# A change to a kernel

A Trainium2 kernel in raw Bass for eight cores. Each change is traced through the code before it is run; then its result is given, and at the end why.

## The inputs

From the reference program:

~~~python
D_MODEL = 1024
BATCH = 8
SEQ = 4096
DEPTH = 1
GLA_HEADS = 4
GLA_DK = 128
GLA_DV = 256
GLA_QK_W = GLA_HEADS * GLA_DK
GLA_V_W = GLA_HEADS * GLA_DV
GATE_RANK = 16
GATE_NORM = 16.0
CHUNK = 64
CONV_W = 1024
CONV_WIDTH = 3
MIX_W = GLA_V_W + CONV_W
SPLITS = [GLA_QK_W, GLA_QK_W, GLA_V_W, GLA_V_W, GATE_RANK, GATE_RANK,
          CONV_W, CONV_W, CONV_W, CONV_W]
IN_W = sum(SPLITS)
EPS = 1e-6
def setup_inputs(seed: int = 0) -> dict:
    key = jax.random.key(seed)
    ks = jax.random.split(key, 14)
    nrm = lambda k_, shp, sc: jax.random.normal(k_, shp, jnp.float32) * sc
    return {
        "x": nrm(ks[0], (BATCH, SEQ, D_MODEL), 1.0),
        "norm_g": 1.0 + nrm(ks[1], (DEPTH, D_MODEL), 0.02),
        "w_in": nrm(ks[2], (DEPTH, D_MODEL, IN_W), D_MODEL ** -0.5),
        "w_gk_f": nrm(ks[3], (DEPTH, GATE_RANK, GLA_QK_W), GATE_RANK ** -0.5),
        "b_gk_f": nrm(ks[4], (DEPTH, GLA_QK_W), 0.1),
        "w_gk_b": nrm(ks[5], (DEPTH, GATE_RANK, GLA_QK_W), GATE_RANK ** -0.5),
        "b_gk_b": nrm(ks[6], (DEPTH, GLA_QK_W), 0.1),
        "gla_norm_g": 1.0 + nrm(ks[7], (DEPTH, GLA_DV), 0.02),
        "conv_w": nrm(ks[8], (DEPTH, CONV_WIDTH, CONV_W), CONV_WIDTH ** -0.5),
        "conv_b": nrm(ks[9], (DEPTH, CONV_W), 0.02),
        "w_out": nrm(ks[10], (DEPTH, MIX_W, D_MODEL), MIX_W ** -0.5),
        "final_g": 1.0 + nrm(ks[11], (D_MODEL,), 0.02),
    }
~~~

## The kernel

This version passes the check below. Parts that the changes do not touch are left out, as marked.

~~~python
import numpy as np
from contextlib import ExitStack
import concourse.bass as bass
import concourse.mybir as mybir
from concourse.bass_utils import run_bass_kernel_spmd
F32 = mybir.dt.float32
BF16 = mybir.dt.bfloat16
I16 = mybir.dt.int16
AF = mybir.ActivationFunctionType
ALU = mybir.AluOpType
D = 1024
KC = 8
NH = 4
IN_W = 7200
EPS = 1e-6
OQ, OK_, OV, OZA, OLR, OB, OC, OH, OZC = 0, 512, 1024, 2048, 3072, 3104, 4128, 5152, 6176
QSCALE = 128.0 ** -0.5
CONV_OFF = (OH, OC, OZC, OB)
NCOL = 50
CONV_BANK = (2, 3, 0, 1)
SCALE_AT = (18, 19, 21, 22, 24, 25, 27, 28)
def build(S=4096):
    NT = S // 128
    NG = S // 512
    UNITS = KC * NG
    U_END = (2 * NG, 4 * NG, 6 * NG, 8 * NG)
    nc = bass.Bass("TRN2", target_bir_lowering=False, dynamic_dma_scratch_size=8192)
    x_d = nc.dram_tensor("x", [S, D], F32, kind="ExternalInput").ap()
    cols_d = nc.dram_tensor("cols", [128, NCOL], F32, kind="ExternalInput").ap()
    w_cv_d = nc.dram_tensor("w_cv", [KC, 128, 4, KC * 128], F32, kind="ExternalInput").ap()
    w_hd_d = nc.dram_tensor("w_hd", [NH, 128, KC, 768], F32, kind="ExternalInput").ap()
    w_lr_d = nc.dram_tensor("w_lr", [128, KC * 32], F32, kind="ExternalInput").ap()
    w_gk_f_d = nc.dram_tensor("w_gk_f", [16, 512], F32, kind="ExternalInput").ap()
    w_gk_b_d = nc.dram_tensor("w_gk_b", [16, 512], F32, kind="ExternalInput").ap()
    w_out_d = nc.dram_tensor("w_out", [2048, D], F32, kind="ExternalInput").ap()
    final_g_d = nc.dram_tensor("final_g", [D], F32, kind="ExternalInput").ap()
    out_d = nc.dram_tensor("out", [S, D], F32, kind="ExternalOutput").ap()
    yT_d = nc.dram_tensor("yT_scratch", [16, 128, S], BF16, kind="Internal").ap()
    wos_d = nc.dram_tensor("wos_scratch", [128, 8, D], BF16, kind="Internal").ap()
    t2_d = nc.dram_tensor("t2_scratch", [NH, NG, 128, 1024], F32, kind="Internal").ap()
    w_out_v = w_out_d.rearrange("(c p) d -> p c d", p=128)
    yT_v = yT_d.rearrange("c p s -> p c s")
    def unit_at(i):
        if i < 2 * NG:
            return i % 2, i // 2
        return i // NG, i % NG
    def unit_of(c, g):
        return 2 * g + c if c < 2 else c * NG + g
    def unit_before(i):
        return i - (2 if i < 2 * NG else 1)
    def summed_with(i):
        g = unit_at(i)[1]
        return ([unit_before(i)] if g else []) + ([i] if g == NG - 1 else [])
    sum_order = [j for i in range(UNITS) for j in summed_with(i)]
    sum_no = {j: k for k, j in enumerate(sum_order)}
# ... lines 56 to 67 left out
    def number(bank, key):
        fills[bank] += 1
        fill_no[key] = (bank, fills[bank])
    def first_part(h, n):
        lo, hi = 4 * U_END[h], 4 * U_END[h + 1]
        if n < 0:
            return lo
        return min(hi, lo + 2 + n * (hi - lo - 2) // (NT - 1))
# ... lines 76 to 117 left out
    with ExitStack() as st:
        def sb(name, shape, dt, stack=st, side=None):
            return stack.enter_context(nc.sbuf_tensor(name, shape, dt, side=side))
        def sem(name):
            return st.enter_context(nc.semaphore(name))
        ps = st.enter_context(nc.psum_tensor("ps", [128, 8, 512], F32))
        psh = ps.bitcast(BF16)
        ident = sb("ident", [128, 128], BF16, side="right")
# ... lines 126 to 128 left out
        gcol, gngc, bgk = cols[:, 0:8], cols[:, 8:10], cols[:, 10:18]
        cw, cb = cols[:, 18:42], cols[:, 42:50]
# ... lines 131 to 137 left out
        junk_o = sb("junk_o", [128, 256], BF16, side="right")
        T = [sb("T%d" % i, [128, 256], F32, side="right") for i in range(2)]
        with ExitStack() as p1:
            gexp = sb("gexp", [128, KC, 128], F32, p1, "right")
            junk_x = sb("junk_x", [128, D], BF16, p1, "right")
            xt = [sb("xt%d" % i, [128, D], F32, p1, "right") for i in range(6)]
            xn = [sb("xn%d" % i, [128, D], BF16, p1, "right") for i in range(4)]
# ... lines 145 to 164 left out
        t2r = [sb("t2r%d" % i, [128, 4, 256], F32) for i in range(2)]
# ... lines 166 to 168 left out
        with ExitStack() as pr:
            sp = sb("sp", [128, 2, 512], F32, pr)
            cum = sb("cum", [128, 2, 512], F32, pr)
            E = sb("E", [128, 2, 512], F32, pr)
# ... lines 173 to 179 left out
            yc = [sb("yc%d" % i, [128, 512], BF16, pf) for i in range(2)]
            sf = [sb("sf%d" % i, [128, 256], BF16, pf) for i in range(4)]
            ytok = [sb("ytok%d" % i, [128, 256], BF16, pf) for i in range(4)]
        with ExitStack() as py:
            y3 = sb("y3", [128, 2, S], BF16, py)
        wob = r4[1].bitcast(BF16)
        def wo_at(c):
            return (4, 0, 12, 8)[c // 4] + c % 4
        full_s = [sem("bank%d_filled" % b) for b in range(8)]
        free_s = [sem("bank%d_evacuated" % b) for b in range(8)]
        s_cst, s_ld, s_wg, s_wlr = sem("const_set"), sem("const_loaded"), sem("wg_loaded"), sem("wlr_loaded")
        s_nb, s_gexp = sem("nbias_done"), sem("gexp_done")
        s_x = [sem("x_loaded%d" % i) for i in range(6)]
        s_ss, s_ln, s_rstd = sem("sumsq_done"), sem("ln_done"), sem("rstd_done")
        s_xa, s_xd = sem("xn_left_done"), sem("xn_right_done")
        s_wc = [[sem("wc%d_%d_loaded" % (i, j)) for j in range(4)] for i in range(2)]
        s_whd = sem("whd_loaded")
        s_sgz, s_halo = sem("sgz_steps"), sem("halo_done")
        s_ta, s_tb, s_tc, s_yc = sem("tap1_done"), sem("tap0_done"), sem("tap2_done"), sem("yc_done")
# ... lines 199 to 212 left out
        s_out = [sem("out_stored%d" % i) for i in range(3)]
        def full(key):
            bank, no = fill_no[key]
            return full_s[bank], no
        def free(key):
            bank, no = fill_no[key]
            return free_s[bank], no
        def stat_cols(i):
            o = 4 * (i % 16)
            return stat[:, o:o + 1], stat[:, o + 1:o + 2], stat[:, o + 2:o + 3]
        def tile_cols(t):
            o = 4 * (t % 4)
            return stat_t[:, o:o + 1], stat_t[:, o + 1:o + 2], stat_t[:, o + 2:o + 3]
        def odd_states(h, n):
            return h * (NT // 2 - 1) + (NT - 1 - n) // 2 + 1
        def group_of(r):
            return NG - 1 - r % NG
        with nc.Block() as block:
            @block.tensor
            def _(e):
                def before(key):
                    bank, no = fill_no[key]
                    if no > 1:
                        e.wait_ge(free_s[bank], no - 1)
                    return bank
                def conv_part(p):
                    i, part = divmod(p, 4)
                    c, g = unit_at(i)
                    b = before(("conv", p))
                    if g == 0:
                        e.wait_ge(s_wc[c % 2][part], 16 * (c // 2 + 1))
                    if c == 0 and part == 0:
                        e.wait_ge(*free(("x", 4 * g + 2)))
                        e.wait_ge(*free(("x", 4 * g + 3)))
                    for k in range(KC):
                        ins = e.matmul(ps[:, b, :], lhsT=wc[c % 2][:, part, k, :], rhs=hT[:, g, k, :],
                                       start=(k == 0), stop=(k == KC - 1))
                    ins.then_inc(full_s[b], 1)
                def lowrank(g):
                    b = before(("lr", g))
                    if g == 0:
                        e.wait_ge(s_wlr, 16)
                    e.wait_ge(*free(("x", 4 * g + 2)))
                    e.wait_ge(*free(("x", 4 * g + 3)))
                    for k in range(KC):
                        ins = e.matmul(ps[0:32, b, :], lhsT=wlr[:, k, :], rhs=hT[:, g, k, :], start=(k == 0), stop=(k == KC - 1))
                    ins.then_inc(full_s[b], 1)
                e.wait_ge(s_cst, 2)
                for t in range(NT):
                    if t >= 4:
                        if t % 4 == 0:
                            lowrank(t // 4 - 1)
                        conv_part(2 * (t - 4))
                    b = before(("x", t))
                    e.wait_ge(s_xd, t + 1)
                    if t >= 4:
                        e.wait_ge(s_xa, t - 3)
                    for c in range(KC):
                        ins = e.transpose(psh[:, b, c * 128:(c + 1) * 128], xn[t % 4][:, c * 128:(c + 1) * 128], ident[:])
                    ins.then_inc(full_s[b], 1)
                    if t >= 4:
                        conv_part(2 * (t - 4) + 1)
                lowrank(NG - 1)
                for p in range(2 * (NT - 4), 2 * NT):
                    conv_part(p)
# ... lines 278 to 288 left out
                    def q_proj(r):
                        b = before(("q", r))
                        if r % NG == 0:
                            e.wait_ge(s_whd, 16 * KC * (h + 1))
                        for k in range(KC):
                            ins = e.matmul(ps[:, b, :], lhsT=whd[:, k, 0:128], rhs=hT[:, group_of(r), k, :], start=(k == 0), stop=(k == KC - 1))
                        ins.then_inc(full_s[b], 1)
                    def k_proj(r):
                        b = before(("k", r))
                        for k in range(KC):
                            ins = e.matmul(ps[:, b, :], lhsT=whd[:, k, 128:256], rhs=hT[:, group_of(r), k, :], start=(k == 0), stop=(k == KC - 1))
                        ins.then_inc(full_s[b], 1)
# ... lines 301 to 383 left out
                    def fwd_product(n):
                        b = before(("S", h * NT + n))
                        if n == 0:
                            e.wait_ge(*free(("vz_lo", h * NG + NG - 1)))
                        e.matmul(ps[:, b, 0:256], lhsT=ktokf[:, n, :], rhs=v[:, n, :], start=True, stop=True).then_inc(full_s[b], 1)
# ... lines 389 to 435 left out
                EARLY = list(range(8, 16)) + list(range(6))
                LATE = [6, 7]
                def out_late(t, half):
                    e.wait_ge(*free(("Y", 16 * (NH - 1) + t // 2)))
                    out_mm(t, half, LATE)
# ... lines 441 to 461 left out
            def _(e):
                def rms_rstd(i, src, n_elems, junk_ap):
                    ss, lnv, rstd = stat_cols(i)
                    e.activation(out=junk_ap, in_=src, func=AF.Square, accum_out=ss).then_inc(s_ss, 1)
                    e.wait_ge(s_ss, i + 1)
                    e.activation(out=lnv, in_=ss, func=AF.Ln, bias=EPS, scale=1.0 / n_elems).then_inc(s_ln, 1)
                    e.wait_ge(s_ln, i + 1)
                    e.activation(out=rstd, in_=lnv, func=AF.Exp, scale=-0.5).then_inc(s_rstd, 1)
                def conv_part(p):
                    i, part = divmod(p, 4)
                    if part == 0:
                        e.wait_ge(*full(("conv", p)))
                        if i >= 2:
                            e.wait_ge(*free(("conv", 4 * (i - 2) + 1)))
                        e.activation(out=hcs[i % 2][:], in_=ps[:, CONV_BANK[0], :], func=AF.Copy).then_inc(free_s[CONV_BANK[0]], 1)
                    elif part == 2:
                        s = sgz[i % 3]
                        e.wait_ge(*full(("conv", p)))
                        if i >= 3:
                            e.wait_ge(s_yc, sum_no[i - 3] + 1)
                        e.activation(out=s[:], in_=ps[:, CONV_BANK[2], :], func=AF.Exp, scale=-1.0).then_inc(s_sgz, 1)
                        e.wait_ge(s_sgz, 3 * i + 1)
                        e.activation(out=s[:], in_=s[:], func=AF.Ln, bias=1.0, scale=1.0).then_inc(s_sgz, 1)
                        e.wait_ge(s_sgz, 3 * i + 2)
                        e.activation(out=s[:], in_=s[:], func=AF.Exp, scale=-1.0).then_inc(s_sgz, 1)
                def lr_evac(g):
                    e.wait_ge(*full(("lr", g)))
                    e.activation(out=lrT[:, g * 512:(g + 1) * 512], in_=ps[0:32, 6, :], func=AF.Copy).then_inc(free_s[6], 1)
                for t in range(NT):
                    e.wait_ge(s_x[t % 6], 16 * (t // 6 + 1))
                    rms_rstd(t, xt[t % 6][:], D, junk_x[:])
                    if t >= 4:
                        e.wait_ge(*full(("x", t - 4)))
                        e.wait_ge(s_rstd, t + 1)
                        e.activation(out=xn[t % 4][:, 0:512], in_=xt[t % 6][:, 0:512], func=AF.Copy, scale=stat_cols(t)[2]).then_inc(s_xa, 1)
                    if t >= 6:
                        if t % 4 == 2:
                            lr_evac(t // 4 - 1)
                        conv_part(2 * (t - 6))
                        conv_part(2 * (t - 6) + 1)
                for p in range(2 * (NT - 6), 2 * (NT - 4)):
                    conv_part(p)
                lr_evac(NG - 1)
                for p in range(2 * (NT - 4), 2 * NT):
                    conv_part(p)
                e.wait_ge(s_nb, 1)
                def gate_sp(r):
                    h = r // NG
                    e.wait_ge(*full(("gkf", r)))
                    if r % NG == 0:
                        e.wait_ge(*free(("conv", 4 * (U_END[h] - 1) + 1)))
                    if r:
                        e.wait_ge(s_cum, 2 * r)
                    e.activation(out=sp[:, 0, :], in_=ps[:, 0, :], func=AF.Exp, bias=nbias[:, h:h + 1], scale=-1.0).then_inc(free_s[0], 1)
                    e.wait_ge(*full(("gkb", r)))
                    e.activation(out=sp[:, 1, :], in_=ps[:, 1, :], func=AF.Exp, bias=nbias[:, 4 + h:5 + h], scale=-1.0).then_inc(free_s[1], 1)
                    e.wait_ge(*free(("gkf", r)))
                    e.wait_ge(*free(("gkb", r)))
                    e.activation(out=sp[:], in_=sp[:], func=AF.Ln, bias=1.0, scale=1.0).then_inc(s_sp, 1)
                def decays(r):
                    h = r // NG
# ... lines 523 to 544 left out
                def score_copy(which, r):
                    n = 4 * group_of(r) + (2 if which == "A1" else 0)
                    e.wait_ge(*full((which, r)))
                    e.activation(out=attm[:, n:n + 2, :], in_=ps[:, 1, 0:256].rearrange("p (j t) -> p j t", j=2), func=AF.Copy).then_inc(s_att, 1)
                def out_rstd(i):
                    e.wait_ge(*full(("O", i)))
                    rms_rstd(NT + i, ps[:, 4 + i % 2, 0:256], 256, junk_o[:])
# ... lines 552 to 586 left out
                def tile_rstd(t):
                    for half in range(2):
                        e.wait_ge(*free(("out", 2 * t + half)))
                    ss, lnv, rstd = tile_cols(t)
                    e.activation(out=junk_r[:], in_=r4[t % 3][:], func=AF.Square, accum_out=ss).then_inc(s_tss, 1)
                    e.wait_ge(s_tss, t + 1)
                    e.activation(out=lnv, in_=ss, func=AF.Ln, bias=EPS, scale=1.0 / D).then_inc(s_tln, 1)
                    e.wait_ge(s_tln, t + 1)
                    e.activation(out=rstd, in_=lnv, func=AF.Exp, scale=-0.5).then_inc(s_trstd, 1)
                hb = (NH - 1) * NT
                for n in range(5):
# ... lines 598 to 609 left out
            def _(e):
                def conv_part(p):
                    i, part = divmod(p, 4)
                    b = CONV_BANK[part]
                    s = sgz[i % 3]
                    if part:
                        e.wait_ge(*full(("conv", p)))
                    if part == 1:
                        e.wait_ge(*free(("conv", p - 1)))
                        if i >= 3:
                            e.wait_ge(s_tc, sum_no[i - 3] + 1)
                        e.tensor_tensor(out=u[i % 3][:, 1:513], in0=ps[:, b, :], in1=hcs[i % 2][:], op=ALU.mult).then_inc(free_s[b], 1)
                    elif part == 2:
                        e.wait_ge(s_sgz, 3 * i + 3)
                        e.tensor_tensor(out=s[:], in0=ps[:, b, :], in1=s[:], op=ALU.mult).then_inc(free_s[b], 1)
                    elif part == 3:
                        e.wait_ge(*free(("conv", p - 1)))
                        e.tensor_tensor(out=s[:], in0=ps[:, b, :], in1=s[:], op=ALU.mult).then_inc(free_s[b], 1)
                        for j in summed_with(i):
                            conv_taps(j)
                def conv_taps(i):
                    c, no = unit_at(i)[0], sum_no[i]
                    w, t = u[i % 3], t1[no % 2]
                    e.wait_ge(s_ta, no + 1)
                    e.wait_ge(s_halo, halo_no[i])
                    e.scalar_tensor_tensor(out=t[:], in0=w[:, 0:512], scalar=cw[:, c:c + 1], in1=t[:],
                                           op0=ALU.mult, op1=ALU.add).then_inc(s_tb, 1)
                    e.wait_ge(s_tb, no + 1)
                    e.scalar_tensor_tensor(out=t[:], in0=w[:, 2:514], scalar=cw[:, 16 + c:17 + c], in1=t[:],
                                           op0=ALU.mult, op1=ALU.add).then_inc(s_tc, 1)
                e.wait_ge(s_ld, 16)
                e.tensor_scalar(out=nbias[:], in0=bgk, scalar1=-1.0, scalar2=None, op0=ALU.mult).then_inc(s_nb, 1)
                e.wait_ge(s_cst, 3)
                for c in range(KC):
                    e.tensor_scalar(out=gexp[:, c, :], in0=gexp[:, c, :], scalar1=gcol[:, c:c + 1], scalar2=None,
                                    op0=ALU.mult).then_inc(s_gexp, 1)
                e.wait_ge(s_gexp, KC)
                def x_evac(t):
                    e.wait_ge(*full(("x", t)))
                    e.tensor_tensor(out=hT[:, t // 4, :, (t % 4) * 128:(t % 4 + 1) * 128],
                                    in0=psh[:, 4 + t % 2, :].rearrange("p (c t) -> p c t", c=KC),
                                    in1=gexp[:], op=ALU.mult).then_inc(free_s[4 + t % 2], 1)
                for t in range(NT + 2):
                    if t < NT:
                        if t >= 4:
                            e.wait_ge(*full(("x", t - 4)))
                        e.wait_ge(s_rstd, t + 1)
                        left = 512 if t >= 4 else 0
                        e.tensor_scalar(out=xn[t % 4][:, left:D], in0=xt[t % 6][:, left:D], scalar1=stat_cols(t)[2], scalar2=None,
                                        op0=ALU.mult).then_inc(s_xd, 1)
                    if t >= 2:
                        x_evac(t - 2)
                    if t >= 6:
                        conv_part(2 * (t - 6))
                        conv_part(2 * (t - 6) + 1)
                for p in range(2 * (NT - 4), 2 * NT):
                    conv_part(p)
                def scans(r):
                    e.wait_ge(s_sp, r + 1)
                    if r % NG == 0:
                        e.wait_ge(s_tc, U_END[r // NG])
                    if r:
                        e.wait_ge(s_Ei, r)
                    e.tensor_tensor_scan(out=cum[:, 0, :], data0=rm[:], data1=sp[:, 0, :], initial=0.0,
                                         op0=ALU.mult, op1=ALU.add).then_inc(s_cum, 1)
                    e.tensor_tensor_scan(out=cum[:, 1, ::-1], data0=rm[:], data1=sp[:, 1, ::-1], initial=0.0,
                                         op0=ALU.mult, op1=ALU.add).then_inc(s_cum, 1)
                def q_decays(r):
                    tok = slice(group_of(r) * 512, (group_of(r) + 1) * 512)
                    e.wait_ge(*full(("q", r)))
                    e.wait_ge(s_E, r + 1)
                    e.scalar_tensor_tensor(out=qf[:, tok], in0=ps[:, 2, :], scalar=QSCALE, in1=E[:, 0, :], op0=ALU.mult, op1=ALU.mult)
                    e.scalar_tensor_tensor(out=qb[:, tok], in0=ps[:, 2, :], scalar=QSCALE, in1=E[:, 1, :],
                                           op0=ALU.mult, op1=ALU.mult).then_inc(free_s[2], 1)
                def k_decays(r):
                    e.wait_ge(*full(("k", r)))
                    e.wait_ge(s_Ei, r + 1)
                    e.tensor_tensor(out=kf[:], in0=ps[:, 3, :], in1=Ei[:, 0, :], op=ALU.mult)
                    e.tensor_tensor(out=kb[:], in0=ps[:, 3, :], in1=Ei[:, 1, :], op=ALU.mult).then_inc(free_s[3], 1)
                def key_copies(r):
                    g = group_of(r)
                    e.wait_ge(*full(("T", r)))
                    e.tensor_copy(out=ktokb[:], in_=psh[:, 0, 0:512].rearrange("p (j d) -> p j d", j=4))
                    e.tensor_copy(out=ktokf[:, 4 * g:4 * g + 4, :],
                                  in_=psh[:, 0, 512:1024].rearrange("p (j d) -> p j d", j=4)).then_inc(free_s[0], 1)
                def score_merge(which, r):
                    n = 4 * group_of(r) + (2 if which == "A1" else 0)
                    e.wait_ge(s_att, 2 * r + (2 if which == "A1" else 1))
                    e.copy_predicated(out=attm[:, n:n + 2, :], mask=pmask[:].bitcast(I16),
                                      data=ps[:, 1, 256:512].rearrange("p (j t) -> p j t", j=2)).then_inc(free_s[1], 1)
                def z_gate(which, r):
                    g = group_of(r)
                    b, j = (4, 2) if which == "vz_hi" else (6, 0)
                    i = 2 * r + (0 if which == "vz_hi" else 1)
                    e.wait_ge(s_sg, 3 * i + 3)
                    if which == "vz_hi" and g < NG - 2:
                        e.wait_ge(s_t2st[g % 2], 16 * (3 * (r // NG) + (NG - 1 - g) // 2))
                    e.tensor_tensor(out=t2r[g % 2][:, j:j + 2, :], in0=ps[:, b:b + 2, 256:512], in1=sg[i % 2][:], op=ALU.mult).then_inc(free_s[b], 1)
                def bwd_states(which, r):
                    h, g = r // NG, group_of(r)
                    n0 = 4 * g + (3 if which == "S_hi" else 1)
                    e.wait_ge(*full((which, r)))
                    e.wait_ge(s_D, 2 * (r + 1))
                    for j in range(2):
# ... lines 714 to 728 left out
                        else:
                            e.wait_ge(*free(("S_hi", r) if which == "S_lo" else ("S_lo", r - 1)))
                        e.scalar_tensor_tensor(out=T[n % 2][:], in0=T[(n + 1) % 2][:], scalar=Dall[:, 1, n + 1:n + 2],
                                               in1=src, op0=ALU.mult, op1=ALU.add).then_inc(last, 1)
                def y_evac(m):
                    h, m1 = divmod(m, 16)
                    g = m1 // 2
                    i = h * NG + g
                    e.wait_ge(*full(("Y", m)))
                    src = psh[:, 6, 0:512].rearrange("p (j t) -> p j t", j=2)
                    if h == NH - 1:
                        e.tensor_copy(out=y3[:, :, m1 * 256:(m1 + 1) * 256], in_=src).then_inc(free_s[6], 1)
                    else:
                        if m1 % 2 == 0 and i >= 2:
                            e.wait_ge(s_yst[i % 2], 16 * (i // 2))
                        e.tensor_copy(out=ystg[i % 2][:, :, (m1 % 2) * 256:(m1 % 2 + 1) * 256], in_=src).then_inc(free_s[6], 1)
                def fwd_state(h, n):
                    i = h * NT + n
                    e.wait_ge(*full(("S", i)))
                    if n == 0:
                        e.wait_ge(s_sbs, (NT - 1) * (h + 1))
                        e.tensor_copy(out=T[0][:], in_=ps[:, 7, 0:256]).then_inc(free_s[7], 1)
                        return
                    if n >= 2:
                        e.wait_ge(s_sf, h * (NT - 1) + n - 1)
                    e.wait_ge(*free(("S", i - 1)))
                    e.scalar_tensor_tensor(out=T[n % 2][:], in0=T[(n + 1) % 2][:], scalar=Dall[:, 0, n - 1:n],
                                           in1=ps[:, 7, 0:256], op0=ALU.mult, op1=ALU.add).then_inc(free_s[7], 1)
                def y_gate(i):
                    h, n = divmod(i, NT)
                    g = n // 4
                    e.wait_ge(s_rstd, NT + i + 1)
                    if n % 4 == 0 and g >= 2:
                        e.wait_ge(s_t2ld[g % 2], 16 * (3 * h + g // 2))
                    if i >= 4:
                        e.wait_ge(*full(("Y", (i - 4) // 2)))
                    e.scalar_tensor_tensor(out=ytok[i % 4][:], in0=ps[:, 4 + i % 2, 0:256], scalar=stat_cols(NT + i)[2],
                                           in1=t2r[g % 2][:, n % 4, :], op0=ALU.mult, op1=ALU.mult).then_inc(free_s[4 + i % 2], 1)
                e.wait_ge(s_cst, 9)
                for h in range(NH):
                    r0 = h * NG
                    if h:
# ... lines 771 to 808 left out
                def slot(n):
                    if n < NT - 1:
                        fwd_state(NH - 1, n)
                    if n:
                        y_gate((NH - 1) * NT + n - 1)
                    if n % 2 == 0 and n >= 4:
                        y_evac(16 * (NH - 1) + (n - 4) // 2)
# ... lines 816 to 824 left out
                def final(t):
                    e.wait_ge(s_trstd, t + 1)
                    if t == 0:
                        e.wait_ge(s_fg, 16)
                    r = r4[t % 3]
                    e.scalar_tensor_tensor(out=r[:], in0=r[:], scalar=tile_cols(t)[2], in1=fg[:],
                                           op0=ALU.mult, op1=ALU.mult).then_inc(s_fin, 1)
# ... lines 832 to 856 left out
            def _(e):
                e.memset(ident[:], 0.0).then_inc(s_cst, 1)
                e.wait_ge(s_cst, 1)
                e.affine_select(out=ident[:], in_=ident[:], compare_op=ALU.not_equal, fill=1.0, base=0,
                                pattern=[[-1, 128]], channel_multiplier=1).then_inc(s_cst, 1)
                e.dma_start(out=wlr[:].rearrange("p k r -> p (k r)"), in_=w_lr_d).then_inc(s_wlr, 16)
                e.memset(gexp[:], 1.0).then_inc(s_cst, 1)
                def load_wc(c, part):
                    if c >= 2:
                        e.wait_ge(*full(("conv", 4 * unit_of(c - 2, NG - 1) + part)))
                    e.dma_start(out=wc[c % 2][:, part, :, :].rearrange("p k c -> p (k c)"), in_=w_cv_d[c, :, part, :]
                                ).then_inc(s_wc[c % 2][part], 16)
                def load_whd(h, k):
                    if h and k == 0:
                        e.wait_ge(*full(("vz_lo", h * NG - 1)))
                    e.dma_start(out=whd[:, k, :], in_=w_hd_d[h, :, k, :]).then_inc(s_whd, 16)
                e.wait_ge(s_x[2], 16)
                for part in range(4):
                    load_wc(0, part)
                e.memset(wg[:], 0.0).then_inc(s_cst, 1)
                e.memset(rm[:], 1.0).then_inc(s_cst, 1)
                e.memset(pmask[:], 1.0).then_inc(s_cst, 1)
                e.wait_ge(s_x[5], 16)
                for part in range(4):
                    load_wc(1, part)
                e.wait_ge(s_cst, 6)
                e.memset(rm[:, 0:512:128], 0.0).then_inc(s_cst, 1)
                for j in range(2):
                    e.affine_select(out=pmask[:, j, :], in_=pmask[:, j, :], compare_op=ALU.is_gt, fill=0.0, base=0,
                                    pattern=[[-1, 128]], channel_multiplier=1).then_inc(s_cst, 1)
                e.dma_start(out=wg[0:16, 0, :], in_=w_gk_f_d).then_inc(s_wg, 16)
                e.dma_start(out=wg[16:32, 1, :], in_=w_gk_b_d).then_inc(s_wg, 16)
                def conv_part(p):
                    i, part = divmod(p, 4)
                    c, g = unit_at(i)
                    if part == 1:
                        e.wait_ge(*free(("conv", p)))
                        w = u[i % 3]
                        if g:
                            prev = u[unit_before(i) % 3]
                            e.tensor_copy(out=w[:, 0:1], in_=prev[:, 512:513]).then_inc(s_halo, 1)
                            e.tensor_copy(out=prev[:, 513:514], in_=w[:, 1:2]).then_inc(s_halo, 1)
                        else:
                            e.memset(w[:, 0:1], 0.0).then_inc(s_halo, 1)
                        if g == NG - 1:
                            e.memset(w[:, 513:514], 0.0).then_inc(s_halo, 1)
                        for j in summed_with(i):
                            no = sum_no[j]
                            if no >= 2:
                                e.wait_ge(s_yc, no - 1)
                            e.tensor_scalar(out=t1[no % 2][:], in0=u[j % 3][:, 1:513], scalar1=cw[:, 8 + c:9 + c],
                                            scalar2=cb[:, c:c + 1], op0=ALU.mult, op1=ALU.add).then_inc(s_ta, 1)
                    elif part == 3:
                        for j in summed_with(i):
                            conv_end(j)
                def conv_end(i):
                    no = sum_no[i]
                    e.wait_ge(s_tc, no + 1)
                    if no >= 2:
                        e.wait_ge(s_ycst[no % 2], 16 * (no // 2))
                    e.tensor_tensor(out=yc[no % 2][:], in0=t1[no % 2][:], in1=sgz[i % 3][:], op=ALU.mult).then_inc(s_yc, 1)
                e.wait_ge(s_ld, 16)
                for p in range(4 * U_END[0]):
                    if p >= 16 and p % 4 == 0 and p < 16 + 4 * KC:
# ... lines 921 to 924 left out
                def decay_ends(r):
                    g = group_of(r)
                    e.wait_ge(s_E, r + 1)
                    e.tensor_copy(out=Dall[:, 0, 4 * g:4 * g + 4], in_=E[:, 0, 127:512:128]).then_inc(s_D, 1)
                    e.tensor_copy(out=Dall[:, 1, 4 * g:4 * g + 4], in_=E[:, 1, 0:512:128]).then_inc(s_D, 1)
                def bwd_casts(which, r):
# ... lines 931 to 933 left out
                    for n in (n0, n0 - 1):
# ... lines 935 to 940 left out
                        e.tensor_scalar(out=sbs[:, n - 1, :], in0=T[n % 2][:], scalar1=Dall[:, 1, n:n + 1], scalar2=None,
                                        op0=ALU.mult).then_inc(s_sbs, 1)
                def fwd_cast(h, n):
                    i = h * NT + n
                    e.wait_ge(*free(("S", i)))
                    if n >= 3:
                        e.wait_ge(*full(("O", i - 3)))
                    e.tensor_scalar(out=sf[(n + 1) % 4][:], in0=T[n % 2][:], scalar1=Dall[:, 0, n:n + 1], scalar2=None,
                                    op0=ALU.mult).then_inc(s_sf, 1)
                def load_wo(j):
                    e.wait_ge(*full(("vz_lo", (NH - 1) * NG + j)))
                    c = 8 + 4 * j
                    e.dma_start(out=wo[:, wo_at(c):wo_at(c) + 4, :], in_=w_out_v[:, c:c + 4, :]).then_inc(s_wol[2 + j], 16)
# ... lines 954 to 981 left out
                def store_out(t):
                    e.wait_ge(s_fin, t + 1)
                    e.dma_start(out=out_d[t * 128:(t + 1) * 128, :], in_=r4[t % 3][:]).then_inc(s_out[t % 3], 16)
# ... lines 985 to 999 left out
            def _(e):
                def load_x(t):
                    if t >= 6:
                        e.wait_ge(s_xd, t - 5)
                    if t >= 10:
                        e.wait_ge(s_xa, t - 9)
                    e.dma_start(out=xt[t % 6][:], in_=x_d[t * 128:(t + 1) * 128, :]).then_inc(s_x[t % 6], 16)
                for t in range(2):
                    load_x(t)
                e.dma_start(out=cols[:], in_=cols_d).then_inc(s_ld, 16)
                def store_yc(i):
                    c, g = unit_at(i)
                    no = sum_no[i]
                    e.wait_ge(s_yc, no + 1)
                    e.dma_start(out=yT_v[:, 8 + c, g * 512:(g + 1) * 512], in_=yc[no % 2][:]).then_inc(s_ycst[no % 2], 16)
                def store_after(p):
                    i, part = divmod(p, 4)
                    if part == 3:
                        for j in summed_with(i):
                            store_yc(j)
                for t in range(2, NT):
                    load_x(t)
                    if t >= 10:
                        store_after(2 * (t - 10))
                        store_after(2 * (t - 10) + 1)
                for p in range(2 * (NT - 10), 2 * NT):
                    store_after(p)
                def store_t2(r):
                    h, g = r // NG, group_of(r)
                    e.wait_ge(*free(("vz_hi", r)))
                    e.wait_ge(*free(("vz_lo", r)))
                    e.dma_start(out=t2_d[h, g], in_=t2r[g % 2][:].rearrange("p t v -> p (t v)")).then_inc(s_t2st[g % 2], 16)
                def load_t2(h, g):
                    for j2 in range(2):
                        e.wait_ge(*free(("O", h * NT + 4 * (g - 2) + 2 + j2)))
                    e.wait_ge(s_t2st[g % 2], 48 * (h + 1))
                    e.dma_start(out=t2r[g % 2][:].rearrange("p t v -> p (t v)"), in_=t2_d[h, g]).then_inc(s_t2ld[g % 2], 16)
                def store_y(m):
                    h, g = m // 16, m % 16 // 2
                    i = h * NG + g
                    e.wait_ge(*free(("Y", m)))
                    e.dma_start(out=yT_v[:, 2 * h:2 * h + 2, g * 512:(g + 1) * 512], in_=ystg[i % 2][:]).then_inc(s_yst[i % 2], 16)
                def stage_w_out(c):
                    if c == 0:
                        for part in range(4):
                            e.wait_ge(*full(("conv", 4 * unit_of(KC - 2, NG - 1) + part)))
                    else:
                        e.wait_ge(s_wos, c)
                    e.dma_start(out=r4[0][:], in_=w_out_v[:, c, :]).then_inc(s_wst, 16)
                def keep_w_out(c):
                    e.wait_ge(s_wos, c + 1)
                    e.dma_start(out=wos_d[:, c, :], in_=wob[:, (c % 2) * D:(c % 2 + 1) * D]).then_inc(s_wost[c % 2], 16)
                def load_wo(j):
                    e.wait_ge(*full(("vz_lo", (NH - 1) * NG + 2 + j)))
                    for i in range(2):
                        e.wait_ge(s_wost[i], 64)
                    e.dma_start(out=wo[:, wo_at(4 * j):wo_at(4 * j) + 4, :], in_=wos_d[:, 4 * j:4 * j + 4, :]).then_inc(s_wol[j], 16)
# ... lines 1057 to 1068 left out
                def load_x4(t):
                    if t >= 3:
                        for half in range(2):
                            e.wait_ge(*free(("out", 2 * (t - 3) + half)))
                    e.dma_start(out=x4[t % 3][:], in_=x_d[t * 128:(t + 1) * 128, :]).then_inc(s_x4[t % 3], 16)
# ... lines 1074 to 1118 left out
_NC_CACHE = {}
def kernel(x, norm_g, w_in, w_gk_f, b_gk_f, w_gk_b, b_gk_b, gla_norm_g, conv_w, conv_b, w_out, final_g):
    x = np.asarray(x, dtype=np.float32)
    B, S, _ = x.shape
    if S not in _NC_CACHE:
# ... lines 1124 to 1147 left out
~~~

## The check

Each version is built for the chip and then run in the instruction-level simulator with its race detector on. The run must end, and the outputs must be finite and agree with the reference within bounds. A version can fail by a data race, a semaphore race, a deadlock, NaN or inf, wrong values, a read of memory that it has not written, or a refusal by the build. The simulator fills memory that was never written with NaN and refuses most reads of bytes that still belong to an earlier tile.

## Change 1, to the kernel above

~~~diff
--- before.py
+++ after.py
@@ -40,14 +40,29 @@
     t2_d = nc.dram_tensor("t2_scratch", [NH, NG, 128, 1024], F32, kind="Internal").ap()
     w_out_v = w_out_d.rearrange("(c p) d -> p c d", p=128)
     yT_v = yT_d.rearrange("c p s -> p c s")
+    FIRST = [(0, 0), (0, 1), (1, 0), (1, 1)] + [(c, g) for g in range(2, NG) for c in range(2)]
     def unit_at(i):
-        if i < 2 * NG:
-            return i % 2, i // 2
-        return i // NG, i % NG
+        return FIRST[i] if i < 2 * NG else (i // NG, i % NG)
     def unit_of(c, g):
-        return 2 * g + c if c < 2 else c * NG + g
+        return FIRST.index((c, g)) if c < 2 else c * NG + g
     def unit_before(i):
-        return i - (2 if i < 2 * NG else 1)
+        c, g = unit_at(i)
+        return unit_of(c, g - 1)
+    def ring(i):
+        return i % 4 if i < 2 * NG else i % 3
+    def ring_before(i):
+        for j in range(i - 1, -1, -1):
+            if ring(j) == ring(i):
+                return j
+        return None
+    def parts_at(t):
+        if t < 4:
+            return []
+        if t < 8:
+            return [t - 4]
+        if t < 12:
+            return list(range(4 + 3 * (t - 8), 7 + 3 * (t - 8)))
+        return [16 + 2 * (t - 12), 17 + 2 * (t - 12)]
     def summed_with(i):
         g = unit_at(i)[1]
         return ([unit_before(i)] if g else []) + ([i] if g == NG - 1 else [])
@@ -138,7 +153,6 @@
         junk_o = sb("junk_o", [128, 256], BF16, side="right")
         T = [sb("T%d" % i, [128, 256], F32, side="right") for i in range(2)]
         with ExitStack() as p1:
-            gexp = sb("gexp", [128, KC, 128], F32, p1, "right")
             junk_x = sb("junk_x", [128, D], BF16, p1, "right")
             xt = [sb("xt%d" % i, [128, D], F32, p1, "right") for i in range(6)]
             xn = [sb("xn%d" % i, [128, D], BF16, p1, "right") for i in range(4)]
@@ -180,6 +194,8 @@
             yc = [sb("yc%d" % i, [128, 512], BF16, pf) for i in range(2)]
             sf = [sb("sf%d" % i, [128, 256], BF16, pf) for i in range(4)]
             ytok = [sb("ytok%d" % i, [128, 256], BF16, pf) for i in range(4)]
+        u.append(t2r[0][:].rearrange("p t v -> p (t v)")[:, 0:514])
+        sgz.append(t2r[1][:].rearrange("p t v -> p (t v)")[:, 0:512])
         with ExitStack() as py:
             y3 = sb("y3", [128, 2, S], BF16, py)
         wob = r4[1].bitcast(BF16)
@@ -188,7 +204,7 @@
         full_s = [sem("bank%d_filled" % b) for b in range(8)]
         free_s = [sem("bank%d_evacuated" % b) for b in range(8)]
         s_cst, s_ld, s_wg, s_wlr = sem("const_set"), sem("const_loaded"), sem("wg_loaded"), sem("wlr_loaded")
-        s_nb, s_gexp = sem("nbias_done"), sem("gexp_done")
+        s_nb = sem("nbias_done")
         s_x = [sem("x_loaded%d" % i) for i in range(6)]
         s_ss, s_ln, s_rstd = sem("sumsq_done"), sem("ln_done"), sem("rstd_done")
         s_xa, s_xd = sem("xn_left_done"), sem("xn_right_done")
@@ -262,16 +278,18 @@
                     if t >= 4:
                         if t % 4 == 0:
                             lowrank(t // 4 - 1)
-                        conv_part(2 * (t - 4))
+                    parts = parts_at(t)
+                    for p in parts[:(len(parts) + 1) // 2]:
+                        conv_part(p)
                     b = before(("x", t))
                     e.wait_ge(s_xd, t + 1)
-                    if t >= 4:
-                        e.wait_ge(s_xa, t - 3)
+                    if t >= 3:
+                        e.wait_ge(s_xa, t - 2)
                     for c in range(KC):
                         ins = e.transpose(psh[:, b, c * 128:(c + 1) * 128], xn[t % 4][:, c * 128:(c + 1) * 128], ident[:])
                     ins.then_inc(full_s[b], 1)
-                    if t >= 4:
-                        conv_part(2 * (t - 4) + 1)
+                    for p in parts[(len(parts) + 1) // 2:]:
+                        conv_part(p)
                 lowrank(NG - 1)
                 for p in range(2 * (NT - 4), 2 * NT):
                     conv_part(p)
@@ -475,10 +493,10 @@
                             e.wait_ge(*free(("conv", 4 * (i - 2) + 1)))
                         e.activation(out=hcs[i % 2][:], in_=ps[:, CONV_BANK[0], :], func=AF.Copy).then_inc(free_s[CONV_BANK[0]], 1)
                     elif part == 2:
-                        s = sgz[i % 3]
+                        s = sgz[ring(i)]
                         e.wait_ge(*full(("conv", p)))
-                        if i >= 3:
-                            e.wait_ge(s_yc, sum_no[i - 3] + 1)
+                        if ring_before(i) is not None:
+                            e.wait_ge(s_yc, sum_no[ring_before(i)] + 1)
                         e.activation(out=s[:], in_=ps[:, CONV_BANK[2], :], func=AF.Exp, scale=-1.0).then_inc(s_sgz, 1)
                         e.wait_ge(s_sgz, 3 * i + 1)
                         e.activation(out=s[:], in_=s[:], func=AF.Ln, bias=1.0, scale=1.0).then_inc(s_sgz, 1)
@@ -487,19 +505,22 @@
                 def lr_evac(g):
                     e.wait_ge(*full(("lr", g)))
                     e.activation(out=lrT[:, g * 512:(g + 1) * 512], in_=ps[0:32, 6, :], func=AF.Copy).then_inc(free_s[6], 1)
+                e.wait_ge(s_cst, 1)
+                e.activation(out=junk_x[:, 0:128], in_=ident[:], func=AF.Square)
                 for t in range(NT):
                     e.wait_ge(s_x[t % 6], 16 * (t // 6 + 1))
                     rms_rstd(t, xt[t % 6][:], D, junk_x[:])
-                    if t >= 4:
-                        e.wait_ge(*full(("x", t - 4)))
+                    if t >= 3:
+                        if t >= 4:
+                            e.wait_ge(*full(("x", t - 4)))
                         e.wait_ge(s_rstd, t + 1)
                         e.activation(out=xn[t % 4][:, 0:512], in_=xt[t % 6][:, 0:512], func=AF.Copy, scale=stat_cols(t)[2]).then_inc(s_xa, 1)
                     if t >= 6:
                         if t % 4 == 2:
                             lr_evac(t // 4 - 1)
-                        conv_part(2 * (t - 6))
-                        conv_part(2 * (t - 6) + 1)
-                for p in range(2 * (NT - 6), 2 * (NT - 4)):
+                        for p in parts_at(t - 2):
+                            conv_part(p)
+                for p in parts_at(NT - 2) + parts_at(NT - 1):
                     conv_part(p)
                 lr_evac(NG - 1)
                 for p in range(2 * (NT - 4), 2 * NT):
@@ -611,14 +632,14 @@
                 def conv_part(p):
                     i, part = divmod(p, 4)
                     b = CONV_BANK[part]
-                    s = sgz[i % 3]
+                    s = sgz[ring(i)]
                     if part:
                         e.wait_ge(*full(("conv", p)))
                     if part == 1:
                         e.wait_ge(*free(("conv", p - 1)))
-                        if i >= 3:
-                            e.wait_ge(s_tc, sum_no[i - 3] + 1)
-                        e.tensor_tensor(out=u[i % 3][:, 1:513], in0=ps[:, b, :], in1=hcs[i % 2][:], op=ALU.mult).then_inc(free_s[b], 1)
+                        if ring_before(i) is not None:
+                            e.wait_ge(s_tc, sum_no[ring_before(i)] + 1)
+                        e.tensor_tensor(out=u[ring(i)][:, 1:513], in0=ps[:, b, :], in1=hcs[i % 2][:], op=ALU.mult).then_inc(free_s[b], 1)
                     elif part == 2:
                         e.wait_ge(s_sgz, 3 * i + 3)
                         e.tensor_tensor(out=s[:], in0=ps[:, b, :], in1=s[:], op=ALU.mult).then_inc(free_s[b], 1)
@@ -629,7 +650,7 @@
                             conv_taps(j)
                 def conv_taps(i):
                     c, no = unit_at(i)[0], sum_no[i]
-                    w, t = u[i % 3], t1[no % 2]
+                    w, t = u[ring(i)], t1[no % 2]
                     e.wait_ge(s_ta, no + 1)
                     e.wait_ge(s_halo, halo_no[i])
                     e.scalar_tensor_tensor(out=t[:], in0=w[:, 0:512], scalar=cw[:, c:c + 1], in1=t[:],
@@ -639,29 +660,30 @@
                                            op0=ALU.mult, op1=ALU.add).then_inc(s_tc, 1)
                 e.wait_ge(s_ld, 16)
                 e.tensor_scalar(out=nbias[:], in0=bgk, scalar1=-1.0, scalar2=None, op0=ALU.mult).then_inc(s_nb, 1)
-                e.wait_ge(s_cst, 3)
-                for c in range(KC):
-                    e.tensor_scalar(out=gexp[:, c, :], in0=gexp[:, c, :], scalar1=gcol[:, c:c + 1], scalar2=None,
-                                    op0=ALU.mult).then_inc(s_gexp, 1)
-                e.wait_ge(s_gexp, KC)
                 def x_evac(t):
                     e.wait_ge(*full(("x", t)))
                     e.tensor_tensor(out=hT[:, t // 4, :, (t % 4) * 128:(t % 4 + 1) * 128],
                                     in0=psh[:, 4 + t % 2, :].rearrange("p (c t) -> p c t", c=KC),
-                                    in1=gexp[:], op=ALU.mult).then_inc(free_s[4 + t % 2], 1)
-                for t in range(NT + 2):
+                                    in1=gcol.unsqueeze(2).to_broadcast([128, KC, 128]), op=ALU.mult).then_inc(free_s[4 + t % 2], 1)
+                def x_scale(t):
+                    if t >= 4:
+                        e.wait_ge(*full(("x", t - 4)))
+                    e.wait_ge(s_rstd, t + 1)
+                    left = 512 if t >= 3 else 0
+                    e.tensor_scalar(out=xn[t % 4][:, left:D], in0=xt[t % 6][:, left:D], scalar1=stat_cols(t)[2], scalar2=None,
+                                    op0=ALU.mult).then_inc(s_xd, 1)
+                for t in (0, 2):
+                    x_scale(t)
+                    x_scale(t + 1)
+                    x_evac(t)
+                    x_evac(t + 1)
+                for t in range(4, NT + 2):
                     if t < NT:
-                        if t >= 4:
-                            e.wait_ge(*full(("x", t - 4)))
-                        e.wait_ge(s_rstd, t + 1)
-                        left = 512 if t >= 4 else 0
-                        e.tensor_scalar(out=xn[t % 4][:, left:D], in0=xt[t % 6][:, left:D], scalar1=stat_cols(t)[2], scalar2=None,
-                                        op0=ALU.mult).then_inc(s_xd, 1)
-                    if t >= 2:
+                        x_scale(t)
+                    if t >= 6:
                         x_evac(t - 2)
-                    if t >= 6:
-                        conv_part(2 * (t - 6))
-                        conv_part(2 * (t - 6) + 1)
+                        for p in parts_at(t - 2):
+                            conv_part(p)
                 for p in range(2 * (NT - 4), 2 * NT):
                     conv_part(p)
                 def scans(r):
@@ -702,6 +724,8 @@
                     b, j = (4, 2) if which == "vz_hi" else (6, 0)
                     i = 2 * r + (0 if which == "vz_hi" else 1)
                     e.wait_ge(s_sg, 3 * i + 3)
+                    if r == 0:
+                        e.wait_ge(s_yc, U_END[0])
                     if which == "vz_hi" and g < NG - 2:
                         e.wait_ge(s_t2st[g % 2], 16 * (3 * (r // NG) + (NG - 1 - g) // 2))
                     e.tensor_tensor(out=t2r[g % 2][:, j:j + 2, :], in0=ps[:, b:b + 2, 256:512], in1=sg[i % 2][:], op=ALU.mult).then_inc(free_s[b], 1)
@@ -764,7 +788,7 @@
                         e.wait_ge(*full(("Y", (i - 4) // 2)))
                     e.scalar_tensor_tensor(out=ytok[i % 4][:], in0=ps[:, 4 + i % 2, 0:256], scalar=stat_cols(NT + i)[2],
                                            in1=t2r[g % 2][:, n % 4, :], op0=ALU.mult, op1=ALU.mult).then_inc(free_s[4 + i % 2], 1)
-                e.wait_ge(s_cst, 9)
+                e.wait_ge(s_cst, 8)
                 for h in range(NH):
                     r0 = h * NG
                     if h:
@@ -860,7 +884,6 @@
                 e.affine_select(out=ident[:], in_=ident[:], compare_op=ALU.not_equal, fill=1.0, base=0,
                                 pattern=[[-1, 128]], channel_multiplier=1).then_inc(s_cst, 1)
                 e.dma_start(out=wlr[:].rearrange("p k r -> p (k r)"), in_=w_lr_d).then_inc(s_wlr, 16)
-                e.memset(gexp[:], 1.0).then_inc(s_cst, 1)
                 def load_wc(c, part):
                     if c >= 2:
                         e.wait_ge(*full(("conv", 4 * unit_of(c - 2, NG - 1) + part)))
@@ -876,24 +899,24 @@
                 e.memset(wg[:], 0.0).then_inc(s_cst, 1)
                 e.memset(rm[:], 1.0).then_inc(s_cst, 1)
                 e.memset(pmask[:], 1.0).then_inc(s_cst, 1)
-                e.wait_ge(s_x[5], 16)
-                for part in range(4):
-                    load_wc(1, part)
-                e.wait_ge(s_cst, 6)
+                e.wait_ge(s_cst, 5)
                 e.memset(rm[:, 0:512:128], 0.0).then_inc(s_cst, 1)
                 for j in range(2):
                     e.affine_select(out=pmask[:, j, :], in_=pmask[:, j, :], compare_op=ALU.is_gt, fill=0.0, base=0,
                                     pattern=[[-1, 128]], channel_multiplier=1).then_inc(s_cst, 1)
                 e.dma_start(out=wg[0:16, 0, :], in_=w_gk_f_d).then_inc(s_wg, 16)
                 e.dma_start(out=wg[16:32, 1, :], in_=w_gk_b_d).then_inc(s_wg, 16)
+                e.wait_ge(s_x[0], 32)
+                for part in range(4):
+                    load_wc(1, part)
                 def conv_part(p):
                     i, part = divmod(p, 4)
                     c, g = unit_at(i)
                     if part == 1:
                         e.wait_ge(*free(("conv", p)))
-                        w = u[i % 3]
+                        w = u[ring(i)]
                         if g:
-                            prev = u[unit_before(i) % 3]
+                            prev = u[ring(unit_before(i))]
                             e.tensor_copy(out=w[:, 0:1], in_=prev[:, 512:513]).then_inc(s_halo, 1)
                             e.tensor_copy(out=prev[:, 513:514], in_=w[:, 1:2]).then_inc(s_halo, 1)
                         else:
@@ -904,7 +927,7 @@
                             no = sum_no[j]
                             if no >= 2:
                                 e.wait_ge(s_yc, no - 1)
-                            e.tensor_scalar(out=t1[no % 2][:], in0=u[j % 3][:, 1:513], scalar1=cw[:, 8 + c:9 + c],
+                            e.tensor_scalar(out=t1[no % 2][:], in0=u[ring(j)][:, 1:513], scalar1=cw[:, 8 + c:9 + c],
                                             scalar2=cb[:, c:c + 1], op0=ALU.mult, op1=ALU.add).then_inc(s_ta, 1)
                     elif part == 3:
                         for j in summed_with(i):
@@ -914,7 +937,7 @@
                     e.wait_ge(s_tc, no + 1)
                     if no >= 2:
                         e.wait_ge(s_ycst[no % 2], 16 * (no // 2))
-                    e.tensor_tensor(out=yc[no % 2][:], in0=t1[no % 2][:], in1=sgz[i % 3][:], op=ALU.mult).then_inc(s_yc, 1)
+                    e.tensor_tensor(out=yc[no % 2][:], in0=t1[no % 2][:], in1=sgz[ring(i)][:], op=ALU.mult).then_inc(s_yc, 1)
                 e.wait_ge(s_ld, 16)
                 for p in range(4 * U_END[0]):
                     if p >= 16 and p % 4 == 0 and p < 16 + 4 * KC:
@@ -1001,11 +1024,14 @@
                 def load_x(t):
                     if t >= 6:
                         e.wait_ge(s_xd, t - 5)
-                    if t >= 10:
-                        e.wait_ge(s_xa, t - 9)
+                    if t >= 9:
+                        e.wait_ge(s_xa, t - 8)
+                    if 4 <= t < 7:
+                        e.wait_ge(s_wc[0][t - 3], 16)
+                    elif t in (8, 9):
+                        e.wait_ge(s_wc[1][2 * (t - 8) + 1], 16)
                     e.dma_start(out=xt[t % 6][:], in_=x_d[t * 128:(t + 1) * 128, :]).then_inc(s_x[t % 6], 16)
-                for t in range(2):
-                    load_x(t)
+                load_x(0)
                 e.dma_start(out=cols[:], in_=cols_d).then_inc(s_ld, 16)
                 def store_yc(i):
                     c, g = unit_at(i)
@@ -1017,12 +1043,15 @@
                     if part == 3:
                         for j in summed_with(i):
                             store_yc(j)
-                for t in range(2, NT):
+                for t in range(1, NT):
                     load_x(t)
                     if t >= 10:
-                        store_after(2 * (t - 10))
-                        store_after(2 * (t - 10) + 1)
-                for p in range(2 * (NT - 10), 2 * NT):
+                        for p in parts_at(t - 6):
+                            store_after(p)
+                for t in range(NT - 6, NT):
+                    for p in parts_at(t):
+                        store_after(p)
+                for p in range(2 * (NT - 4), 2 * NT):
                     store_after(p)
                 def store_t2(r):
                     h, g = r // NG, group_of(r)
~~~

### Trace

1. The hunks in order.
- `FIRST`, `unit_at`, `unit_of`, `unit_before`: new order of the first 2·NG = 16 units.
- `ring`, `ring_before`: four slots of `u`/`sgz` for i < 16, three after. `parts_at`: new schedule of conv parts.
- `gexp` and `s_gexp` removed; `u[3]`, `sgz[3]` become views of `t2r[0]`, `t2r[1]`.
- Tensor: `parts_at`, and `s_xa` needed from t = 3.
- Scalar: ring, a dummy Square, left half from t = 3, `parts_at(t - 2)`.
- Vector: ring, broadcast `gcol`, new order of x_scale and x_evac, a wait in `z_gate`, `s_cst` 9 to 8.
- Pool: `s_cst` counts, `load_wc(1)` moved behind `s_x[0]` ≥ 32, ring.
- Sync: `load_x` waits, cols moved, stores rescheduled.

2. Unit order. `FIRST` = (0,0),(0,1),(1,0),(1,1),(0,2),(1,2),(0,3),(1,3)… For i = 1, `unit_before` = `unit_of(0,0)` = 0; i = 3 gives 2; i = 4 gives `unit_of(0,1)` = 1; i = 5 gives 3; i = 6 gives 4. `unit_before` for g = 0 would ask for g = -1, but `summed_with` and the Pool code guard with g. For i ≥ 16, c·NG+g-1 as before. Sums: i=1 sums 0, i=3 sums 2, i=4 sums 1, i=5 sums 3, i=6 sums 4. Units 14 and 15 sum 12,14 and 13,15. `sum_order` = 0,2,1,3,4,5,…; it is a permutation.

3. `parts_at` coverage at NT = 32: t 4–7 give 0–3; t 8–11 give 4–15; t = 12 gives 16,17; t = 31 gives 54,55. The remainder starts at 2·28 = 56. Complete. Scalar: t = 6..31 runs `parts_at(4..29)`, then 30, 31, then 56 on. Vector: t = 6..33 runs 4..31, then 56. Sync: t = 10..31 runs 4..25, then 26..31, then 56. Each engine covers each part once in order.

4. Does the tensor engine read hT that exists? Unit 0 (g=0) parts 0–3 at t=4..7: part 0 waits for x2, x3 evacuated, and the even/odd evacs are in Vector order. Unit 1 is (0,1), parts 4–7. Part 4 has c=0, part=0, so it waits on `free(("x",6))`, `free(("x",7))`; parts 4–6 are at t=8, with 4 and 5 issued before transpose 8. x7's transposes were issued at t=7. Vector evacuates x7 at t = 9, after `x_scale(9)`, which needs `full(("x",5))`; and at t=8 after x_scale(8), x_evac(6), then `parts_at(6)` = [2]. Part 2 is filled. At t=9 x_evac(7) follows x_scale(9), whose `s_rstd` ≥ 10 needs Scalar at t = 9: before that Scalar does `parts_at(6)` = [2] at t=8. All are filled. Then `xt[9%6]` load: needs `s_xd` ≥ 4, `s_xa` ≥ 1, and `s_wc[1][3]`; that is examined in step 5. Unit 2 is (1,0) and unit 3 (1,1), parts 8–15: hT g=0,1 both ready. Unit 4 (0,2), part 16 at t=12, waits x10, x11, evacuated by Vector at t=12, 13. Before x_evac(11) Vector runs, at t=12, `parts_at(10)` = 10–12, filled at tensor t = 10, 11. No cycle. Unit 5 (1,2) has no wait of its own, but unit 4 comes earlier on the queue.

5. Could the DMA gates form a cycle? `load_x(4)` waits `s_wc[0][1]`, 5 waits [2], 6 waits [3]. Pool issues `load_wc(0)` after `s_x[2]` ≥ 16, which is `load_x(2)`: no dependence back. `load_x(8)` waits `s_wc[1][1]`, 9 waits [3]. Pool issues `load_wc(1)` after `s_x[0]` ≥ 32, i.e. x6 loaded. `load_x(6)` needs `s_xd` ≥ 1 and `s_wc[0][3]`. Pool before that waits `s_cst` ≥ 5: ident 2, wg, rm, pmask = 5. Closed. `s_ld` for cols comes after `load_x(0)`. Is `s_x[0]` ≥ 32 ambiguous? x6 is issued after `s_xd` ≥ 1, itself behind x0's full load, so one load at a time. x12 could pass it on to 48, but ≥ is a threshold met only with x6's complete 16.

6. xt reuse. x6 overwrites xt[0] after s_xd ≥ 1; tile 0 was scaled whole by Vector, and the Square read precedes rstd. x9 overwrites xt[3]: tile 3's left half is Scalar, first `s_xa`, so t=9 needs ≥ 1 = t-8. Correct. Tensor t=3 waits `s_xa` ≥ 1 = t-2. Correct. xn[3] on first use has no predecessor; x_scale(3) with left = 512 writes only the right half. Scalar at t=3 skips the full wait properly.

7. Vector prologue: x_scale(0), x_scale(1), x_evac(0), x_evac(1), then 2, 3. Before, x_evac(0) followed x_scale(2). Banks 4, 5: transposes 2, 3 wait free no. 1. At t=4 and 5 only x_scale runs; t=6 starts x_evac(4). x_scale(4) waits full x0. Transpose 4 needs `s_xd` ≥ 5 and conv part 0 before, which waits on x3's evac, done earlier. Transpose 5 waits part 1, whose bank 3 is fresh; `wc[0][1]` is loaded. Transposes 6, 7 wait for evacs 4, 5, at Vector t=6, 7. At t = 6 Vector first runs x_scale(6), needing full x2. Fine. Part 0 on Vector does nothing (`if part`).

8. Bank cycles. Tensor t=8: part 4 into bank 2 needs Scalar's part 0 copy, at Scalar t=6, after lr_evac(0), t%4==2. lowrank(0) is tensor t=4, bank 6. Part 5 (bank 3) needs Vector's part 1 at t=7: `parts_at(5)` = [1]. Part 5 is before transpose 8. Vector t=7 needs x_scale(7), x_evac(5); fine. Part 6 (bank 0), after transpose 8, needs Vector part 2 at t=8, after x_scale(8), x_evac(6), which need tensor only to transpose 6; `s_rstd` ≥ 9 needs x8's load, `s_wc[1][1]`, and no later tensor work. Part 7 (bank 1) at tensor t=9 before transpose 9 needs Vector's part 3 at t = 9, after x_scale(9), x_evac(7). Closed. Part 8 needs part 4's Scalar copy, at Scalar t=10: `parts_at(8)` = 4,5,6. Scalar t=10 first needs x10 and full x6, and lr_evac(1): lowrank(1) is at tensor t=8. Load x10 needs `s_xd` ≥ 5, `s_xa` ≥ 2, then `store_after` follows it. Part 8 sits at tensor t=9 before transpose 9 (parts 7, 8 first). Scalar t=10 requires nothing from transpose 9. Vector t=10: x_scale(10) needs rstd 11, x_evac(8) needs transpose 8, before. Then parts 4–6. Part 9 (after transpose 9) needs Vector part 5 at t=10; part 10, 11 (tensor t=10, before transpose 10) need Vector parts 6 and 7: part 7 is at Vector t=11, behind x_evac(9), transpose 9: done. x_scale(11) needs full x7. Part 12 needs Scalar part 8 at t=11; x11 load follows store_after(0) at t=10. Parts 13, 14 (t=11, before transpose 11) need Vector parts 9 (t=11) and 10 (t=12, behind x_evac(10), transpose 10). Part 15 after it needs Vector part 11 at t=13? `parts_at(10)` = 10,11,12, so t=12. Part 16 needs Scalar's 12, t=12. x12's load sits behind store_after(1). Fine.

9. Sync stalls: at t=16 and later, `parts_at(10)` = 10–12 includes part 11 (unit 2, no sums); t=15 has 7 (unit 1, sum 0); t=17 has 15 (unit 3, sum 2). `store_yc(2)` needs Pool conv_end(2), at unit 3's part 15, needing Vector part 15, at t=13 (`parts_at(11)`). Vector's x13 loads precede. No cycle.

10. Ring: i < 16 uses 4 slots. `u[3]`: 514 of 1024 fp32 columns of t2r[0]; `sgz[3]` 512 of t2r[1]. `ring_before(16)`: ring 1, so j=13; 17 (ring 2) gives 14; 18 (ring 0) gives 16? ring(16)=16%3=1, ring(17)=2, ring(18)=0; slot 0's last is 12. Correct. Slot use: unit 4 overwrites slot 0 of unit 0 once sum 0 is done, `s_tc` ≥ 1. Unit 5 overwrites slot 1, unit 1, summed at i=4: `s_tc` ≥ 3. Is Vector's conv_taps(1) at part 19 ahead of part 21? Yes. Unit 6: slot 2, unit 2, sum_no 1. Unit 17 overwrites slot 2 of 14, summed at 14. Does any later halo touch a dead slot? `prev` writes occur before prev's sum. Unit 3's ring 3 and prev unit 2's slot 2 are live. Scalar's sgz wait: unit 5 part 2 waits `s_yc` ≥ 3, from Pool conv_end(1) at part 19; no cycle.

11. Does waiting on `s_tc` cover Pool's own read of u (tap 1)? conv_taps waits `s_ta` ≥ no+1, so yes. Halo copy reads of `prev[:,512]` by Pool: for i=4, prev = 1 read before tap 1 of 1 on Pool's queue. But w[1:2] of unit j and prev's column 513 write are covered by `halo_no`, whose lines are left out (56–117).12. `z_gate` at r = 0 writes t2r[1] after `s_yc` ≥ 16, all sixteen ring units finished on Pool. r = 1 writes t2r[0] later on Vector's queue. Vector has already issued all 64 first parts by then, so the wait is satisfiable. The t2r placement beside the phase-one buffers rests partly on left-out lines; the visible order puts it before `pf`.

13. Constants. Increments: ident 2, three memsets (5), rm stripe (6), two selects (8). Vector's final wait 8 matches. The broadcast `gcol` is one SBUF input against one PSUM input, legal by the Trainium skill's PSUM page, and cols is loaded before: Vector's `s_ld` wait precedes.

14. The added Scalar pair: `e.wait_ge(s_cst, 1)` then `e.activation(out=junk_x[:, 0:128], in_=ident[:], func=AF.Square)`. Which write does 1 prove? Pool: `e.memset(ident[:], 0.0).then_inc(s_cst, 1)`, then `e.wait_ge(s_cst, 1)`, then `e.affine_select(out=ident[:], in_=ident[:], …).then_inc(s_cst, 1)`. Value 1 is the memset only; the select is 2. At value 1 both engines are released: Scalar reads all of ident while Pool rewrites all of it. Pool's select waits for nothing from Scalar, and Scalar does not wait for 2. The Trainium skill's overview says engines run in parallel, synchronized only through semaphores, and calls unsynced access to the same memory a real hazard. The tensor engine's own wait is `s_cst` 2, the finished value. The junk result is never used, so values survive, but the pair is unordered on every schedule.

15. Weighing. The schedule, rings, banks and counts close on the printed lines. The read of `ident` against the in-place `affine_select` has no order either way and comes at the very start. A race detector is expected to report it as a data race before anything else.

Verdict before the run: it fails with a data race (chance of passing: 6 in 100).

### Result

The version failed with a data race.

~~~text
RaceCondition: Single-core race (core 0)
WRITE(ident) without proper synchronization with prior op READ(ident) which is Activation instruction #1, but this WRITE is only synchronized with Activation instructions through #0.
Prior Instruction I-8161 : ACT Activation out=[dt.bfloat16@junk_x_set:[[1024, 128], [1, 128]]] in=[dt.bfloat16@ident_set:[[128, 128], [1, 128]], 0, 1, 0] func=ActivationFunctionType.Square 
Current Instruction I-14815 :  PL TensorScalarAffineSelect out=[dt.bfloat16@ident_set:[[128, 128], [1, 128]]] in=[R[Pool_val_1065353216_14816], dt.bfloat16@ident_set:[[128, 128], [1, 128]]] base=0 pattern=[[-1, 128]] channel_multiplier=1 compare_op=AluOpType.not_equal fill_value=nan  update:S[const_set]++1
~~~

## Trying a fix

Step 14 found it: Activation #1, the added Square, reads `ident` after `s_cst` ≥ 1, unordered with Pool's `affine_select`, the message's WRITE, which is ordered only through Activation #0. A repair can make Scalar wait for 2. The Square's `junk_x` write also lacks a wait before tile 0's Square; `junk_o` avoids that overlap.

~~~diff
--- before.py
+++ after.py
@@ -506,6 +506,6 @@
                     e.wait_ge(*full(("lr", g)))
                     e.activation(out=lrT[:, g * 512:(g + 1) * 512], in_=ps[0:32, 6, :], func=AF.Copy).then_inc(free_s[6], 1)
-                e.wait_ge(s_cst, 1)
-                e.activation(out=junk_x[:, 0:128], in_=ident[:], func=AF.Square)
+                e.wait_ge(s_cst, 2)
+                e.activation(out=junk_o[:, 0:128], in_=ident[:], func=AF.Square)
                 for t in range(NT):
                     e.wait_ge(s_x[t % 6], 16 * (t // 6 + 1))
~~~

Count 2 comes from the `affine_select` itself, and no later printed line writes `ident`, so the read is ordered. Pool reaches it without needing Scalar. `junk_o` already exists, and its printed later use follows many `s_ss` waits, so no space or semaphore is added. The remaining risk is a fault the early stop hid: the `t2r` views, the halo numbers and the allocation rest on left-out lines. Chance of passing: 77 in 100.

The patched version passed the check.

The run confirms that the patched version passes the check; it was not run on a chip. Waiting for 2 cures the read of `ident`, and no order beyond that is added by the other edit, `junk_o` for `junk_x`. No run tested that edit alone, so its need is not proven. The dummy Square stays and nothing of the change is given up, except that this Square now starts after the select.

## Why change 1 failed

The deciding rule is that a wait on a shared counter proves none of the steps counted later, so a reader on another engine has to wait for the last in-place write, or the next write has to wait for the reader. The counts come from the code, and the overview of the Trainium skill says engines order only through semaphores.

Before the change the tensor engine's `e.wait_ge(s_cst, 2)` came ahead of its transposes, and no other printed line read `ident` but Pool's own in-place `affine_select`.

By the code a chip's result would not change: the Square's output is never used and the read leaves `ident` as it is, so only the checker objects.

The trace in hindsight. Step 14 decided it, and its counts of 1 for the memset and 2 for the select hold. Step 4 is false in "10–12, filled at tensor t = 10, 11": `parts_at(10)` is [10, 11, 12], and all three are issued at tensor t = 10; its conclusion is unharmed. Step 14 did not look at the shared output `junk_x`, which the repair also changes. Step 11 left `halo_no` to lines that are not printed, and step 12 rested the placement of `t2r` partly on such lines. The patched version keeps the new rings, schedule, DMA gates and broadcast `gcol`, so the simulator accepts those; the chip is not settled by that.

To carry over. When a change adds a reader of a constant that is built in several in-place steps on another engine, check which step produces the semaphore value it waits for, and that no later step rewrites the constant without waiting for the reader. Check the added instruction's output buffer against its neighbours too, even when the result is discarded.
